# A change to a kernel

A Trainium2 kernel in raw Bass. Each change is traced through the code before it is run; then its result is given, and at the end why.

## The inputs

From the reference program:

~~~python
D_MODEL = 1024
BATCH = 1
SEQ = 256
DEPTH = 1
A_HEADS = 4
A_HEAD_DIM = 128
IDX_HEADS = 8
IDX_DIM = 64
TOPK_MAX = 256
B_HEADS = 4
B_KEY_DIM = 128
B_VAL_DIM = 128
B_CHUNK = 64
C_HEADS = 4
C_Q_RANK = 384
C_KV_RANK = 256
C_NOPE = 128
C_ROPE = 64
C_V = 128
ROPE_THETA = 10000.0
REL_BUCKETS = 32
REL_MAX_DIST = 128
D_FF = -(-8 * D_MODEL // (3 * 256)) * 256
QBLOCK = 128
EPS = 1e-6
N_BRANCH = 3
NEG_BIG = -1e30
LB_FLOOR = 1e-30
A_WIDTH = A_HEADS * A_HEAD_DIM
B_WIDTH = B_HEADS * B_VAL_DIM
C_WIDTH = C_HEADS * C_V
IN_SPLITS = (A_HEADS * A_HEAD_DIM, A_HEAD_DIM, A_HEAD_DIM,
             IDX_HEADS * IDX_DIM, IDX_DIM, IDX_HEADS,
             B_HEADS * B_KEY_DIM, B_HEADS * B_KEY_DIM,
             B_HEADS * B_VAL_DIM, B_HEADS * B_VAL_DIM,
             C_Q_RANK, C_KV_RANK, C_ROPE,
             N_BRANCH * D_MODEL)
IN_COLS = sum(IN_SPLITS)
PLE_DIM = 256
HEAD_DIM = 64
FOX_HEADS = 8
SB_HEADS = 8
FOX_WIDTH = FOX_HEADS * HEAD_DIM
D_FF_2 = 2816
def setup_inputs(seed=0):
    out = dict(first_inputs(seed))
    for name, value in second_inputs(seed + 1).items():
        if name != "x":
            out[name + "_2"] = value
    return out
def setup_inputs(seed=0):
    import zlib
    import numpy as np
    out = dict(_drawn_inputs(seed))
    spreads = {}
    factors = {'mla_q_norm': 8.0,
     'mla_kv_norm': 8.0,
     'hgrn_out_norm': 8.0,
     'attn_norm': 3.34,
     'ffn_norm': 5.05,
     'final_norm': 2.706,
     'ffn1_norm_2': 2.786,
     'forget_bias_2': 45.888,
     'q_norm_2': 8.0,
     'k_norm_2': 8.0,
     'ffn2_norm_2': 3.329,
     'ple_norm_2': 54.144}
    for name, (base, spread) in spreads.items():
        noise = np.random.default_rng([zlib.crc32(name.encode()), seed]).standard_normal(out[name].shape)
        drawn = base * np.exp(spread * noise) if base else spread * noise
        out[name] = __import__('jax').numpy.asarray(drawn.astype(out[name].dtype))
    for name, factor in factors.items():
        out[name] = (out[name] * factor).astype(out[name].dtype)
    return out
~~~

## The kernel

This version passes the check below. Parts that the changes do not touch are left out, as marked.

~~~python
from contextlib import ExitStack
import numpy as np
import concourse.bass as bass
from concourse import mybir
F32 = mybir.dt.float32
F32R = mybir.dt.float32r
I32 = mybir.dt.int32
ACT = mybir.ActivationFunctionType
ALU = mybir.AluOpType
AX = mybir.AxisListType
P = 128
T = 256
NT = T // P
# ... lines 14 to 17 left out
A_H, B_H, C_H = 4, 4, 4
# ... lines 19 to 22 left out
FOX_H, HD = 8, 64
BUCKETS, MAX_DIST = 32, 128
EPS = 1e-6
NEG = -1e30
LB_FLOOR = 1e-30
AVW = P + IDX_H
# ... lines 29 to 40 stand in the diff
             ("lb_logits", B_H), ("hgrn_out", 1), ("q_norm", 1), ("k_norm", 1)]
VEC, _at = {}, 0
for _n, _c in VEC_SIZES:
# ... lines 44 to 46 left out
def bucket_thresholds():
    exact = BUCKETS // 2
# ... lines 49 to 53 left out
def constants():
# ... lines 55 to 61 left out
    c[:, C_CM + P:C_CM + T] = np.where(col <= row, 0, np.float32(NEG))
    c[:, C_SCM + P:C_SCM + T] = np.where(col < row, 0, np.float32(NEG))
    c[:, C_S01:C_S01 + P] = 1
    c[:, C_S01 + P:C_S01 + T] = col < row
    c[:, C_TRI:C_TRI + P] = row <= col
    c[:, C_TRI + P:C_TRI + T] = 1
    for i, h in enumerate(LEVELS):
        if h == 0:
            m = row == col
# ... lines 71 to 83 stand in the diff
    c[:, C_SIGN] = np.where(r % 64 < 32, -1, 1)
    return c
def stream_plan():
    tiles, first = [], {}
    def add(name, n, cols, half):
        first[name] = len(tiles)
        tiles.extend((name, i, cols, half) for i in range(n))
# ... lines 91 to 119 left out
BLOCKS, ENDS = {}, {}
# ... lines 121 to 138 left out
        BLOCKS[name] = n
# ... lines 140 to 146 left out
def order_of_work():
    o, tile = [], [0]
    def tiles(n):
        for _ in range(n):
            o.append(("tile", tile[0]))
            tile[0] += 1
    def steps(*names):
        o.extend(("step", s) for s in names)
    def phase(name, n):
# ... lines 156 to 169 stand in the diff
    tiles(1); steps("top_d1", "decay_a", "mla_norm")
    tiles(1); steps("decay_xa", "mla_normed")
# ... lines 172 to 174 left out
    tiles(1); steps("level_x1", "level_m1", "lev0", "level_e2")
    tiles(1); steps("level_x2", "level_m2", "lev1", "level_e3")
    tiles(1); steps("level_x3", "level_m3", "dsa_s0", "lev2", "level_e4")
    tiles(1); steps("dsa_p0", "level_x4", "level_m4", "lev3", "level_e5")
# ... lines 179 to 185 left out
    tiles(1); steps("far")
# ... lines 187 to 198 left out
    tiles(1); steps("column4")
# ... lines 200 to 226 left out
def area_turns(uses):
    taken = [s for kind, s in ORDER if kind == "step" and uses(s)]
# ... lines 229 to 238 stand in the diff
def build(nc, a, out_t):
    with ExitStack() as ctx:
        sems = {}
        def S(name):
            if name not in sems:
                sems[name] = ctx.enter_context(nc.semaphore(name))
            return sems[name]
        top = [nc.sbuf_base + (-nc.sbuf_base) % 64]
        def at(name, shape, off, dt=F32):
            return nc.alloc_sbuf_tensor_at(name, [P, *shape], dt, offset=off)
        def fixed(name, shape, dt=F32):
# ... lines 250 to 257 left out
        con = fixed("con", (N_CONST,))
# ... lines 259 to 268 left out
        def arena(name, off, shape, dt=F32):
            assert off + int(np.prod(shape)) <= ARENA, name
            return at(name, shape, base + 4 * off, dt)
# ... lines 272 to 295 left out
        qn = arena("qn", 12288, (C_H, T))
        qpe = arena("qpe", 13312, (2, T))
        kn = arena("kn", 13824, (C_H, T))
# ... lines 299 to 304 left out
        bi = arena("bi", 19728, (NT, B_H * P))
        cq = arena("cq", 20752, (3, T))
        ckv = arena("ckv", 21520, (2, T))
        kpe = arena("kpe", 22032, (T,))
        cos = arena("cos", 22288, (T,))
        sin = arena("sin", 22544, (T,))
        hb = arena("hb", 22800, (B_H * T,))
        hk = arena("hk", 23824, (B_H * T,))
# ... lines 313 to 319 stand in the diff
        chosen = [arena("chosen0", 6144, (P,)), arena("chosen1", 6272, (T,))]
        posf = arena("posf", 23952, (T,))
        relb = arena("relb", 24208, (A_H,))
        zval = arena("zval", 24216, (4, A_H))
        posqf = arena("posqf", 24232, (NT, 32))
        posqi = nc.alloc_sbuf_tensor_at("posqi", [P, NT, 32], I32, offset=base + 4 * 24296)
        posi = nc.alloc_sbuf_tensor_at("posi", [P, T], I32, offset=base + 4 * 24464)
# ... lines 327 to 386 left out
        acc = [ctx.enter_context(nc.psum_tensor(f"acc{i}", [P, 512], F32)) for i in range(4)]
        area_a = ctx.enter_context(nc.psum_tensor("area_a", [P, 4, T], F32))
# ... lines 389 to 394 stand in the diff
            return slice(64 * (h % 2), 64 * (h % 2) + 64)
        HEAD_OF_SLOT = (0, 2, 1, 3)
        def heads4(v, n):
            return v.unsqueeze(1).to_broadcast([P, 4, n])
        def causal(tt, c0):
            return con[:, c0 + (P if tt == 0 else 0):c0 + T]
# ... lines 401 to 429 left out
        def freed_before(n):
            return LEFT_PSUM[n][1] - 1
# ... lines 432 to 452 stand in the diff
                sp.wait_ge(S("w_lo"), lo_needed)
                sp.dma_start(raw[:, slot, 0:n], src).then_inc(S(f"w_loaded{slot}"), 16)
            def load_run(name, count):
                g0 = FIRST[name]
                n = TILES[g0][2]
                with sp.Fori(0, count // 2) as i:
                    for j in range(2):
                        load(a[name][i * 2 + j], j, n, i * 4 + 2 * (g0 + j) - 2)
            def place_bias(tt):
                sp.wait_ge(S("bias_staged"), tt + 1)
# ... lines 463 to 467 left out
            for g, (name, i, n, _) in enumerate(TILES):
                if name[2:4] in ("gu", "dn"):
# ... lines 470 to 472 left out
                    if name == "w_gu0" and i == KF - 1:
                        sp.wait_ge(S("block_freed"), freed_before(BLOCKS["gu0"]) + 1)
                        sp.dma_start(fb[0:FOX_H, :], a["forget_bias"].rearrange("(h b) -> h b", b=1))\
                            .then_inc(S("fb_loaded"), 16)
                    if name == "w_gu2" and i == KF - 1:
                        sp.wait_ge(S("block_freed"), freed_before(BLOCKS["gu2"]) + 1)
                        sp.dma_start(praw[:], a["pT"].rearrange("k p t -> p k t")).then_inc(S("p_loaded"), 16)
# ... lines 480 to 484 left out
            for k in range(KD):
                sp.wait_ge(S("out_ready"), k + 1)
                sp.dma_start(out_t[k], x[:, k, :]).then_inc(S("stored"), 16)
            sp.wait_ge(S("stored"), 16 * KD)
        @block.tensor
        def _(pe):
            def mm(out, w, m, start, stop):
                return nc.tensor.matmul(out, w, m, start=start, stop=stop, skip_group_check=True)
# ... lines 493 to 530 left out
            def keep_warm(n, times):
                bank_free(n)
                for _ in range(times):
                    mm(acc[n % 4][:, T:2 * T], ones_row[:, 0:P], ones_row[:], True, True)
# ... lines 535 to 547 left out
            def factor_column():
# ... lines 549 to 552 left out
                m.then_inc(S("t_full"), 1)
# ... lines 554 to 557 left out
            def mixer_split(name, branch):
                if (name, branch) == ("w_up1", 1):
                    pe.wait_ge(S("hgrn_split"), 1)
                else:
                    last = {"w_up1": ("dsa_o", None, "mla_o"), "w_up2": ("fox_o1", "sb_o1")}[name][branch]
                    pe.wait_ge(S("a_freed"), TURN_A[last] + 1)
            def tile(g):
# ... lines 565 to 618 left out
                elif name == "w_fvl":
# ... lines 620 to 623 left out
                    for half in range(2):
# ... lines 625 to 631 left out
                        for k in range(2):
                            c = c0 + k * FVL + 512
                            m = one_region(acc[(n0 + 2) % 4][0:FOX_H, :], whi[:, slot, c:c + FOX_H],
                                           wlo[:, slot, c:c + FOX_H], hs[:, k0 + k, :], k0 + k == 0, k0 + k == KD - 1)
# ... lines 636 to 639 left out
                        elif (i, half) == (1, 0):
                            factor_column()
                    if i == 0:
# ... lines 643 to 649 stand in the diff
                        bank_free(n)
                        half_ready(g, b // 2)
# ... lines 652 to 704 left out
            def take(step):
                if step in TURN_A and TURN_A[step]:
                    pe.wait_ge(S("a_freed"), TURN_A[step])
                return area_a
            def take_t(step):
                if TURN_T[step]:
                    pe.wait_ge(S("t_freed"), TURN_T[step])
                return area_t
            flat = lambda v: v.rearrange("p a b -> p (a b)")
            def attend(step, pt0, pt1, value, value_block, turned, per_pair):
                have(value_block)
                pe.wait_ge(S("t_freed"), TURN_T[turned] + 1)
# ... lines 717 to 725 left out
                m.then_inc(S("a_full"), 1)
            def transposes(step, probs, tt, tag, turn):
# ... lines 728 to 733 left out
                m.then_inc(S("t_full"), 1)
            def level(step):
                lv = int(step[3:])
                pe.wait_ge(S("level_e"), lv + 1)
                o = take(step) if step in TURN_A else take_t(step)
                for h in range(B_H):
                    for tt in range(NT):
                        at_ = slice(T * h + P * tt, T * h + P * tt + P)
                        if lv == 0:
                            w, m_ = hk[:, at_], flat(bq)[:, at_]
                        else:
                            w = m_ = he[lv % 2][:, at_]
# ... lines 746 to 786 stand in the diff
                    have(BLOCKS["iq"] + 1 + 2 * hg)
                    o = take(name)
                    for j in range(4):
                        h = 4 * hg + HEAD_OF_SLOT[j]
                        m = mm(o[:, j, 0:keys(tt)], iq[cols(h), h // 2, queries(tt)], ik[cols(h), 0:keys(tt)],
                               True, True)
                    m.then_inc(S("a_full"), 1)
                elif name.startswith("dsa_s"):
# ... lines 795 to 799 left out
                    m.then_inc(S("a_full"), 1)
# ... lines 801 to 804 left out
                elif name == "mla_norm":
# ... lines 806 to 809 left out
                    m.then_inc(S("t_full"), 1)
                elif name == "rope_k":
                    have(BLOCKS["kpe_ik"])
                    o = take(name)
                    mm(o[:, 0, :], swap, kpe[:], True, True).then_inc(S("a_full"), 1)
                elif name == "rope_q":
                    have(BLOCKS["q_c"] + 5)
                    o = take(name)
                    for j in range(2):
                        m = mm(o[:, j, :], swap, qpe[:, j, :], True, True)
                    m.then_inc(S("a_full"), 1)
                elif name.startswith("mla_s"):
                    tt = int(name[5])
                    have(BLOCKS["kv_c"] + 3)
                    pe.wait_ge(S("rope_done"), 3)
# ... lines 825 to 832 stand in the diff
                elif name == "mla_o":
                    attend(name, m_pt0, m_pt1, lambda c, h: vc[:, c, P * h:P * h + P],
# ... lines 835 to 837 left out
                elif name == "far":
                    pe.wait_ge(S("level_e"), 9)
                    o = take(name)
                    for h in range(B_H):
                        m = mm(o[:, h, 0:P], he[0][:, T * h:T * h + P], he[0][:, T * h + P:T * h + T], True, True)
                    m.then_inc(S("a_full"), 1)
                elif name == "hgrn_o":
# ... lines 845 to 852 left out
                    m.then_inc(S("a_full"), 1)
                elif name == "hgrn_n":
# ... lines 855 to 858 left out
                    m.then_inc(S("t_full"), 1)
                elif name in ("norm_fq", "norm_fk"):
# ... lines 861 to 866 left out
                    m.then_inc(S("t_full"), 1)
                elif name.startswith(("fox_s", "sb_s")):
# ... lines 869 to 880 left out
                    m.then_inc(S("a_full"), 1)
# ... lines 882 to 932 left out
        def _(act):
            def fn(out, in_, f, **kw):
                return nc.scalar.activation(out, in_, f, **kw)
            def link(ins):
                link.n += 1
                ins.then_inc(S("act_step"), 1)
                act.wait_ge(S("act_step"), link.n)
            link.n = 0
            flat = lambda v: v.rearrange("p a b -> p (a b)")
# ... lines 942 to 1032 left out
            def hs_high(value_sem, value_base, src):
                for k in range(KD):
                    act.wait_ge(S(value_sem), value_base + k + 1)
                    fn(hs[:, k, 0:T], src(k), ACT.Copy).then_inc(S("hs_hi"), 1)
# ... lines 1037 to 1041 left out
            def norm(name):
# ... lines 1043 to 1049 left out
                act.wait_ge(S("t_full"), TURN_T[name] + 1)
                fn(xr[:], area_t[:, 0, :], ACT.Sqrt, scale=1.0 / D, bias=epsb[:, 0:1]).then_inc(S("t_freed"), 1)
# ... lines 1052 to 1061 left out
            def turned(step, tag, tt, pt0, pt1):
                act.wait_ge(S("t_full"), TURN_T[step] + 1)
# ... lines 1064 to 1068 left out
            def out_high(step, dst):
                act.wait_ge(S("a_full"), TURN_A[step] + 1)
                n = dst.shape[1]
                fn(dst, area_a[:, 0:n, :], ACT.Copy).then_inc(S("mix_hi"), 1)
# ... lines 1073 to 1078 left out
            def step(name):
# ... lines 1080 to 1085 left out
                elif name.startswith("idx"):
                    tt, hg = int(name[3]), int(name[4])
                    act.wait_ge(S("a_full"), TURN_A[name] + 1)
                    if tt:
                        act.wait_ge(S("scored"), 1)
                    fn(relu_l[:, 4 * hg:4 * hg + 4, 0:keys(tt)], area_a[:, :, 0:keys(tt)], ACT.Relu,
                       scale=IDX_D ** -0.5 * IDX_H ** -0.5).then_inc(S("a_freed"), 1)
# ... lines 1093 to 1098 left out
                elif name == "input_squares":
# ... lines 1100 to 1102 left out
                    fn(flat(nsq[:, 3:5, :]), flat(ckv[:, :, :]), ACT.Square).then_inc(S("mla_squares"), 1)
                elif name == "mla_norm":
                    act.wait_ge(S("t_full"), TURN_T[name] + 1)
                    for i, n in enumerate((QR, KVR)):
                        ins = fn(nrm[:, i, :], area_t[:, i, :], ACT.Ln, scale=1.0 / n, bias=epsb[:, 0:1])
                    link(ins)
                    fn(flat(nrm[:, :, :]), flat(nrm[:, :, :]), ACT.Exp, scale=-0.5).then_inc(S("t_freed"), 1)
                elif name == "mla_normed":
                    act.wait_ge(S("mla_value"), 1)
                    fn(cqs[:, :, 0:T], nval[:, 0:3, :], ACT.Copy)
                    fn(ckvs[:, :, 0:T], nval[:, 3:5, :], ACT.Copy).then_inc(S("mla_hi"), 1)
                elif name.startswith("mla_s"):
                    exps("mla", m_sc, m_p, int(name[5]), int(name[5]) + 1)
                elif name.startswith("mla_t"):
# ... lines 1117 to 1127 stand in the diff
                    fn(st[:, 44:48], st[:, 40:44], ACT.Exp).then_inc(S("lb_exp"), 1)
                elif name == "bound1":
                    act.wait_ge(S("lb_ready"), 1)
# ... lines 1131 to 1141 left out
                elif name == "decay_xc":
                    act.wait_ge(S("decay_sum"), 1)
                    fn(hk[:], flat(bf[:, :, :]), ACT.Sigmoid, scale=-1.0).then_inc(S("key_sig"), 1)
# ... lines 1145 to 1149 left out
                elif name == "hgrn_n":
                    act.wait_ge(S("t_full"), TURN_T[name] + 1)
                    rms_factor(hx[1][:], flat(area_t), P, "t_freed")
                elif name == "hgrn_gate":
                    act.wait_ge(S("copied"), LEFT_PSUM[BLOCKS["bg"] + 3][1])
                    fn(flat(bg[:, :, :]), flat(bg[:, :, :]), ACT.Silu).then_inc(S("hgrn_gate"), 1)
# ... lines 1156 to 1159 left out
                elif name == "hgrn_o":
                    act.wait_ge(S("a_full"), TURN_A[name] + 1)
                    fn(hx[0][:], flat(area_a), ACT.Square).then_inc(S("hgrn_squares"), 1)
# ... lines 1163 to 1179 left out
                elif name in ("norm_fq", "norm_fk"):
                    act.wait_ge(S("t_full"), TURN_T[name] + 1)
# ... lines 1182 to 1184 left out
                    if name == "norm_fk":
                        act.wait_ge(S("t_freed"), TURN_T[name] + 1)
                        fn(flat(n2r[:, :, :]), flat(n2r[:, :, :]), ACT.Exp, scale=-0.5).then_inc(S("head_factor"), 1)
# ... lines 1188 to 1194 left out
                elif name.startswith("sb_s"):
                    hg, tt = int(name[-2]), int(name[-1])
                    n = 2 * hg + tt + 1
                    act.wait_ge(S("a_full"), TURN_A[name] + 1)
                    ks = keys(tt)
                    fn(s_z[:, :, 0:ks], area_a[:, :, 0:ks], ACT.Copy, scale=HD ** -0.5)
                    fn(s_a[:, :, 0:ks], area_a[:, :, 0:ks], ACT.Abs, scale=HD ** -0.5).then_inc(S("a_freed"), 1)
                    act.wait_ge(S("a_freed"), TURN_A[name] + 1)
# ... lines 1203 to 1216 left out
                elif name == "split_p":
                    act.wait_ge(S("p_loaded"), 16)
                    fn(ps[:, :, 0:T], praw[:, :, :], ACT.Copy).then_inc(S("p_hi"), 1)
# ... lines 1220 to 1231 left out
        def _(dve):
            v = nc.vector
            flat = lambda w: w.rearrange("p a b -> p (a b)")
            def link(ins):
                link.n += 1
                ins.then_inc(S("dve_step"), 1)
                dve.wait_ge(S("dve_step"), link.n)
# ... lines 1239 to 1368 left out
            def hs_low(name, k, src):
                dve.wait_ge(S("hs_hi"), KD * HS_ORDER.index(name) + k + 1)
                v.tensor_tensor(hs[:, k, T:2 * T], src, hs[:, k, 0:T].bitcast(F32), ALU.subtract)\
                    .then_inc(S("hs_lo"), 1)
            def late_low(n):
                name, k = LATE_BLOCK[n]
                dve.wait_ge(S("hs_hi"), KD * HS_ORDER.index(name) + k + 1)
# ... lines 1376 to 1383 left out
            def mean_factor(name):
                if name == "norm2":
                    dve.wait_ge(S("t_full"), TURN_T[name] + 1)
# ... lines 1387 to 1390 left out
                dve.wait_ge(S("t_freed"), TURN_T[name] + 1)
# ... lines 1392 to 1409 left out
            def row_max(tag, sc, tt):
                neg, _, _ = softmax_columns(tag)
                v.tensor_reduce(neg, sc[:, :, 0:keys(tt)], AX.X, ALU.max, negate=True)\
                    .then_inc(S(f"{tag}_negmax"), 1)
            def out_low(step, dst, n_done):
                dve.wait_ge(S("mix_hi"), n_done)
                n = dst.shape[1]
                v.tensor_tensor(dst[:, :, T:2 * T], area_a[:, 0:n, :], dst[:, :, 0:T].bitcast(F32), ALU.subtract)\
# ... lines 1418 to 1433 stand in the diff
                dve.wait_ge(S("t_full"), TURN_T["drel"] + 1)
                v.tensor_tensor(zval[:, :, :], area_t[:, 0, 0:A_H].unsqueeze(1).to_broadcast([P, 4, A_H]),
                                con[:, C_BM:C_BM + 4].unsqueeze(2).to_broadcast([P, 4, A_H]), ALU.mult)\
                    .then_inc(S("t_freed"), 1)
                dve.wait_ge(S("t_freed"), TURN_T["drel"] + 1)
                hi, lo = (z[:, 28:156].rearrange("p (g c) -> p g c", c=32)[:, :, 0:A_H] for z in (zhi, zlo))
                link(v.tensor_copy(hi, zval[:, :, :]))
                v.tensor_tensor(lo, zval[:, :, :], hi.bitcast(F32), ALU.subtract).then_inc(S("drel_split"), 1)
            def top(part, tt):
# ... lines 1443 to 1445 left out
                if part == "a":
                    dve.wait_ge(S("a_freed"), TURN_A[f"idx{tt}1"] + 1)
                    dve.wait_ge(S("block_freed"), freed_before(BLOCKS["avw"]) + 2)
                    dve.wait_ge(S("masks_loaded"), 16)
                    for i in range(IDX_H):
                        into = causal(tt, C_CM) if i == 0 else sc
                        h = i // 4 * 4 + HEAD_OF_SLOT[i % 4]
                        ins = v.scalar_tensor_tensor(sc, relu_l[:, i, 0:ks], iw[:, tt, h:h + 1], into,
# ... lines 1454 to 1456 left out
                    ins.then_inc(S("scored"), 1)
# ... lines 1458 to 1481 left out
            def exponents(lv):
# ... lines 1483 to 1485 left out
                if lv < 8:
# ... lines 1487 to 1492 left out
                    if half < CHUNK:
                        ins = v.tensor_tensor(er, br, mid, ALU.subtract)
                    else:
                        ins = v.tensor_copy(er, br)
                    ins.then_inc(S("exponents"), 1)
# ... lines 1498 to 1508 left out
            def decayed(lv):
# ... lines 1510 to 1514 left out
                _, qr = level_parts(flat(bq[:, :, :]), half)
                v.tensor_tensor(el, el, kl, ALU.mult)
                v.tensor_tensor(er, er, qr, ALU.mult).then_inc(S("level_e"), 1)
            def step(name):
                if name in NORMS:
                    norm(name)
# ... lines 1521 to 1532 stand in the diff
                elif name.startswith("dsa_s"):
                    tt = int(name[5])
                    ks = keys(tt)
                    b = bias[:, :, 0:P] if tt == 0 else bias[:, :, P:P + T]
                    dve.wait_ge(S("a_full"), TURN_A[name] + 1)
                    dve.wait_ge(S("bias_placed"), 16 * 8)
                    v.scalar_tensor_tensor(d_sc[:, :, 0:ks], area_a[:, :, 0:ks], float(P) ** -0.5, b,
                                           ALU.mult, ALU.add).then_inc(S("a_freed"), 1)
                    dve.wait_ge(S("a_freed"), TURN_A[name] + 1)
# ... lines 1542 to 1554 left out
                elif name == "mla_normed":
                    dve.wait_ge(S("t_freed"), TURN_T["mla_norm"] + 1)
                    for k in range(5):
                        src = cq[:, k, :] if k < 3 else ckv[:, k - 3, :]
                        g = VEC["mla_q_norm"] + k if k < 3 else VEC["mla_kv_norm"] + k - 3
                        ins = v.scalar_tensor_tensor(nval[:, k, :], src, vec[:, g:g + 1], nrm[:, k // 3, :],
                                                     ALU.mult, ALU.mult)
                    ins.then_inc(S("mla_value"), 1)
# ... lines 1563 to 1571 left out
                elif name.startswith("mla_s"):
                    tt = int(name[5])
                    ks = keys(tt)
                    dve.wait_ge(S("a_full"), TURN_A[name] + 1)
                    v.scalar_tensor_tensor(m_sc[:, :, 0:ks], area_a[:, :, 0:ks], float(NOPE + ROPE) ** -0.5,
                                           heads4(causal(tt, C_CM), ks), ALU.mult, ALU.add)\
                        .then_inc(S("a_freed"), 1)
                    dve.wait_ge(S("a_freed"), TURN_A[name] + 1)
                    row_max("mla", m_sc, tt)
# ... lines 1581 to 1586 stand in the diff
                    dve.wait_ge(S("lb_exp"), 1)
                    link(v.reciprocal(st[:, 48:52], st[:, 44:48]))
                    link(v.tensor_tensor(st[:, 52:56], st[:, 44:48], st[:, 48:52], ALU.mult))
# ... lines 1590 to 1609 left out
                elif name.startswith("lev") and not name.startswith("level"):
                    lv = int(name[3:])
                    in_a = name in TURN_A
                    dve.wait_ge(S("a_full" if in_a else "t_full"), (TURN_A if in_a else TURN_T)[name] + 1)
# ... lines 1614 to 1616 left out
                    v.copy_predicated(out, m.to_broadcast([P, 8, P]), src)\
                        .then_inc(S("a_freed" if in_a else "t_freed"), 1)
                    dve.wait_ge(S("a_freed" if in_a else "t_freed"), (TURN_A if in_a else TURN_T)[name] + 1)
                    dve.sem_inc(S("hgrn_merged"), 1)
                elif name == "far":
                    dve.wait_ge(S("a_full"), TURN_A[name] + 1)
                    v.tensor_copy(h1[:, :, :], area_a[:, :, 0:P]).then_inc(S("a_freed"), 1)
                    dve.wait_ge(S("a_freed"), TURN_A[name] + 1)
                    dve.sem_inc(S("hgrn_merged"), 1)
                elif name == "hgrn_n":
                    dve.wait_ge(S("t_freed"), TURN_T[name] + 1)
                    g = VEC["hgrn_out"]
                    v.scalar_tensor_tensor(hx[2][:], flat(area_a), vec[:, g:g + 1], hx[1][:], ALU.mult, ALU.mult)\
                        .then_inc(S("a_freed"), 1)
                elif name == "hgrn_v":
                    dve.wait_ge(S("a_freed"), TURN_A["hgrn_o"] + 1)
                    dve.wait_ge(S("hgrn_gate"), 1)
                    v.tensor_tensor(hx[2][:], hx[2][:], flat(bg[:, :, :]), ALU.mult).then_inc(S("hgrn_value"), 1)
# ... lines 1635 to 1658 left out
                elif name.startswith("fox_s"):
                    hg, tt = int(name[-2]), int(name[-1])
                    ks = keys(tt)
                    dve.wait_ge(S("a_full"), TURN_A[name] + 1)
                    dve.wait_ge(S("fox_biased"), NT * hg + tt + 1)
                    v.scalar_tensor_tensor(f_sc[:, :, 0:ks], area_a[:, :, 0:ks], float(HD) ** -0.5,
                                           fox_bias[tt][:, 4 * hg:4 * hg + 4, :], ALU.mult, ALU.add)\
                        .then_inc(S("a_freed"), 1)
                    dve.wait_ge(S("a_freed"), TURN_A[name] + 1)
# ... lines 1668 to 1670 left out
                elif name.startswith(("fox_o", "sb_o")):
                    fox, hg = name[0] == "f", int(name[-1])
                    order = ["fox_o0", "sb_o0", "fox_o1", "sb_o1"]
                    out_low(name, osplit2[0 if fox else 1][:, 2 * hg:2 * hg + 2, :], 3 + order.index(name))
# ... lines 1675 to 1677 left out
                        v.tensor_tensor(ps[:, k, T:2 * T], praw[:, k, :], ps[:, k, 0:T].bitcast(F32), ALU.subtract)\
                            .then_inc(S("p_split"), 1)
# ... lines 1680 to 1686 stand in the diff
            def tables():
                two_pi = [6.28125, 1.9350051879882812e-03, 3.01991598196e-07]
                magic = 1.5 * 2 ** 23
                link(v.tensor_scalar(ang[:], posf[:], con[:, C_INVF:C_INVF + 1], None, ALU.mult))
# ... lines 1691 to 1704 left out
            def rotate(name, j, w, last):
                dve.wait_ge(S("a_full"), TURN_A[name] + 1)
                link(v.tensor_tensor(w, w, cos[:], ALU.mult))
                ins = v.tensor_tensor(rotated[:], area_a[:, j, :], sin[:], ALU.mult)
                if last:
                    ins.then_inc(S("a_freed"), 1)
                    dve.wait_ge(S("a_freed"), TURN_A[name] + 1)
# ... lines 1712 to 1714 left out
            def decay(part):
# ... lines 1716 to 1722 left out
                elif part == "b":
                    dve.wait_ge(S("sig_log"), 1)
                    link(v.scalar_tensor_tensor(hx[1][:], flat(bf[:, :, :]), 0.0, hx[0][:], ALU.min, ALU.subtract))
                    for h in range(B_H):
# ... lines 1727 to 1729 left out
                        ins = v.tensor_scalar(hx[0][:, s], hx[1][:, s], base_, floor, ALU.add, ALU.subtract)
                    ins.then_inc(S("decay_u"), 1)
# ... lines 1732 to 1755 left out
            v.memset(ones_row[:], 1.0).then_inc(S("ones_set"), 1)
            dve.wait_ge(S("ones_set"), 1)
# ... lines 1758 to 1767 left out
        def _(pool):
            def gated_sums(up, mixed, block0, blocks, mixed_before):
                for u in range(blocks):
                    branch, k = u // KD, u % KD
                    pool.wait_ge(S("block_freed"), freed_before(block0 + u) + 1)
                    if branch == 0:
                        pool.sem_inc(S("mixed"), 1)
# ... lines 1775 to 1778 left out
            def sum_squares(i):
                if i:
                    pool.wait_ge(S("t_full"), TURN_T[SUMMED_NORMS[i - 1]] + 1)
# ... lines 1782 to 1796 left out
            def spread_forget():
                pool.wait_ge(S("forget_sums"), 1)
                pool.dma_start(rows, negf[0:FOX_H, :]).then_inc(S("forget_out"), 16)
                pool.wait_ge(S("forget_out"), 16)
                for n in range(FOX_H):
                    h = n // 4 * 4 + HEAD_OF_SLOT[n % 4]
                    pool.dma_start(decay_of[:, n, :], rows[h].partition_broadcast(P)).then_inc(S("forget_spread"), 16)
                pool.wait_ge(S("forget_spread"), 16 * FOX_H)
                for hg in range(2):
                    for tt in range(NT):
# ... lines 1807 to 1812 stand in the diff
            sum_squares(2)
            spread_forget()
# ... lines 1815 to 1817 left out
def tiled(w, n_out):
    k, n = w.shape
# ... lines 1820 to 1828 left out
def kernel(**inputs):
# ... lines 1830 to 1834 left out
    aq, ak, av, iq, ik, iw, bq, bf, bi, bg, cq, ckv, kpe, gl = np.split(w, np.cumsum(sizes)[:-1].tolist(), axis=1)
# ... lines 1836 to 1902 left out
~~~

## The check

Each version is built for the chip and then run in the instruction-level simulator with its race detector on. The run must end, and the outputs must be finite and agree with the reference within bounds. A version can fail by a data race, a semaphore race, a deadlock, NaN or inf, wrong values, a read of memory that it has not written, or a refusal by the build. The simulator fills memory that was never written with NaN and refuses most reads of bytes that still belong to an earlier tile. The race detector takes semaphore waits and drains, with what follows from them, as order. Queue order serves between TensorE's matmuls and transposes, except in the row-tile case below; on another engine it does not order a compute instruction's write after an earlier compute instruction's read, whatever the distance. It also counts as data races, when nothing orders them, two engines on one PSUM bank and 32-partition quadrant, reads included; two matmuls from different row tiles of one tiling mode into one bank and quadrant; and two Pool instructions in which different Q7 cores both read or both write the same 16 partitions, the cores being counted from each operand's start partition. A wait on an engine's compute instruction covers its earlier compute instructions. Most reads of SBUF or PSUM bytes last written under another tensor's name are refused, padding included.

## Change 1, to the kernel above

~~~diff
--- before.py
+++ after.py
@@ -29,12 +29,11 @@
 FVL = FOX_H * HD + FOX_H
 SLOT = 4 * FVL
 ARENA = 29024
-C_ONE, C_INVF, C_SIGN, C_THR, C_BM, C_ID, C_ONE64, C_SWAP = 0, 128, 129, 130, 131, 136, 264, 392
-EARLY_CONST = 520
-C_CM, C_SCM, C_S01, C_TRI, C_LEV = 520, 776, 1032, 1288, 1544
+C_INVF, C_SIGN, C_THR, C_BM, C_DIF, FIRST_CONST = 0, 1, 2, 3, 8, 136
+C_ONE, C_ID, C_ONE64, C_SWAP, EARLY_CONST = 136, 264, 392, 520, 648
+C_CM, C_SCM, C_S01, C_TRI, C_LEV = 648, 904, 1160, 1416, 1672
 LEVELS = (0, 1, 2, 4, 8, 16, 32, 64)
-C_SEL = C_LEV + P * len(LEVELS)
-N_CONST = C_SEL + P * FOX_H
+N_CONST = C_LEV + P * len(LEVELS)
 R_DIF = 32
 VEC_SIZES = [("attn_norm", KD), ("ffn_norm", KD), ("final_norm", KD), ("ffn1_norm", KD), ("mix_norm", KD),
              ("ffn2_norm", KD), ("ple_norm", KD), ("mla_q_norm", QR // P), ("mla_kv_norm", KVR // P),
@@ -71,13 +70,11 @@
         else:
             m = (row // (2 * h) == col // (2 * h)) & (row % (2 * h) < h) & (col % (2 * h) >= h)
         c[:, C_LEV + P * i:C_LEV + P * (i + 1)] = m
-    for h in range(FOX_H):
-        c[h, C_SEL + P * h:C_SEL + P * (h + 1)] = 1
     for b in range(BUCKETS):
         for g in range(4):
-            c[R_DIF + b, C_SEL + BUCKETS * g + b] = 1
+            c[R_DIF + b, C_DIF + BUCKETS * g + b] = 1
             if b + 1 < BUCKETS:
-                c[R_DIF + b, C_SEL + BUCKETS * g + b + 1] = -1
+                c[R_DIF + b, C_DIF + BUCKETS * g + b + 1] = -1
     c[:, C_THR] = np.tile(np.array([NEG] + bucket_thresholds(), np.float32), 4)
     c[:, C_BM:C_BM + 4] = row // BUCKETS == np.arange(4)[None, :]
     c[:, C_INVF] = (10000.0 ** (-(2.0 * (r % 32)) / ROPE)).astype(np.float32)
@@ -156,14 +153,14 @@
         assert FIRST[name] == tile[0], (name, tile)
         o.append(("ffn" if "gu" in name or "dn" in name else "tiles", name))
         tile[0] += n
-    steps("norm0", "distances")
-    tiles(1); steps("bound0", "drel", "mask0")
-    tiles(1); steps("bound1", "idx00", "bias0", "mask1")
-    tiles(1); steps("idx01", "tables", "bias1", "mask2")
-    tiles(1); steps("top_a0", "idx10", "bias2", "mask3")
-    tiles(1); steps("top_b0", "idx11", "bias3")
-    tiles(1); steps("mask4", "top_c0", "bias4", "mask5")
-    tiles(1); steps("top_d0", "bias5")
+    steps("distances", "mask0", "mask2", "drel", "mask1", "norm0", "bias0", "bias1", "bias2")
+    tiles(1); steps("bound0", "mask3")
+    tiles(1); steps("bound1", "idx00", "bias3", "mask4")
+    tiles(1); steps("idx01", "tables", "mask5", "bias4")
+    tiles(1); steps("top_a0", "idx10")
+    tiles(1); steps("top_b0", "idx11", "bias5")
+    tiles(1); steps("top_c0")
+    tiles(1); steps("top_d0")
     tiles(1); steps("top_a1")
     tiles(1); steps("input_squares", "top_b1")
     tiles(1); steps("top_c1")
@@ -229,10 +226,10 @@
     return {s: n for n, s in enumerate(taken)}
 def takes_a(s):
     return (s.startswith(("idx", "rope_", "dsa_s", "dsa_o", "mla_s", "mla_o", "fox_s", "fox_o", "sb_s", "sb_o", "hgrn_o"))
-            or s in ("lev0", "far"))
+            or s in ("lev0", "far", "bias1"))
 def takes_t(s):
     return (s.startswith(("norm", "dsa_t", "mla_t", "fox_t", "sb_t", "hgrn_n"))
-            or s in ("column4", "drel", "bias1", "bias5", "mla_norm", "lev1", "lev2", "lev3", "lev4", "lev5", "lev6", "lev7"))
+            or s in ("column4", "drel", "bias5", "mla_norm", "lev1", "lev2", "lev3", "lev4", "lev5", "lev6", "lev7"))
 TURN_A, TURN_T = area_turns(takes_a), area_turns(takes_t)
 NORMS = [s for k, s in ORDER if s in [f"norm{i}" for i in range(7)]]
 LATE_NORMS = ("norm1", "norm2", "norm4", "norm5", "norm6")
@@ -313,7 +310,8 @@
         he = [arena(f"he{i}", 24848 + 1024 * i, (B_H * T,)) for i in range(2)]
         h0 = arena("h0", 26896, (B_H, T))
         h1 = arena("h1", 27920, (B_H, P))
-        mask = [arena(f"mask{i}", 2048 + 2048 * i, (2048,), F32R) for i in range(2)]
+        masks = [arena(f"mask{i}", 2048 * i, (2048,), F32R) for i in range(3)]
+        MASK_BUFFER = (1, 2, 0, 1, 2, 1)
         stage = [arena("stage0", 6656, (512,)), arena("stage1", 7168, (1024,))]
         zhi = arena("zhi", 28704, (156,), F32R)
         zlo = arena("zlo", 28864, (156,), F32R)
@@ -389,6 +387,13 @@
         area_t = ctx.enter_context(nc.psum_tensor("area_t", [P, 4, T], F32))
         def keys(tt):
             return P * (tt + 1)
+        def mask_operands(i):
+            tt = 0 if i < 2 else 1
+            ks, n = keys(tt), 2048 // keys(tt)
+            q0 = n * i if tt == 0 else n * (i - 2)
+            return (masks[MASK_BUFFER[i]][:].rearrange("p (q s) -> p q s", q=n),
+                    posf[:, 0:ks].unsqueeze(1).to_broadcast([P, n, ks]), con[:, C_THR:C_THR + 1],
+                    posqf[:, tt, q0:q0 + n].unsqueeze(2).to_broadcast([P, n, ks]), ALU.add, ALU.is_le)
         def queries(tt):
             return slice(P * tt, P * tt + P)
         def cols(h):
@@ -432,21 +437,22 @@
         block = ctx.enter_context(nc.Block())
         @block.sync
         def _(sp):
-            e = EARLY_CONST
+            f, e = FIRST_CONST, EARLY_CONST
+            sp.dma_start(con[:, 0:f], a["consts"][:, 0:f]).then_inc(S("tables_loaded"), 16)
+            sp.dma_start(relb[R_DIF:R_DIF + BUCKETS, :], a["rel_bias"].rearrange("(b h) -> b h", h=A_H))\
+                .then_inc(S("rel_loaded"), 16)
+            sp.dma_start(posi[:], a["pos"].partition_broadcast(P)).then_inc(S("pos_loaded"), 16)
+            by_group = a["pos"].rearrange("(t r q) -> r t q", t=NT, r=4)
+            for r in range(4):
+                sp.dma_start(posqi[32 * r:32 * r + 32, :, :], by_group[r].partition_broadcast(32))\
+                    .then_inc(S("pos_loaded"), 16)
             xT = a["xT"].rearrange("k p t -> p k t")
             for half in range(2):
                 c = slice(half * KD // 2, (half + 1) * KD // 2)
                 sp.dma_start(x[:, c, :], xT[:, c, :]).then_inc(S(f"x_loaded{half}"), 16)
             sp.dma_start(vec[:], a["vecs"]).then_inc(S("vec_loaded"), 16)
             sp.dma_start(raw[:, 0, 0:TILES[0][2]], a["w_projT_a"][0]).then_inc(S("w_loaded0"), 16)
-            sp.dma_start(con[:, 0:e], a["consts"][:, 0:e]).then_inc(S("con_loaded"), 16)
-            sp.dma_start(posi[:], a["pos"].partition_broadcast(P)).then_inc(S("pos_loaded"), 16)
-            by_group = a["pos"].rearrange("(t r q) -> r t q", t=NT, r=4)
-            for r in range(4):
-                sp.dma_start(posqi[32 * r:32 * r + 32, :, :], by_group[r].partition_broadcast(32))\
-                    .then_inc(S("pos_loaded"), 16)
-            sp.dma_start(relb[R_DIF:R_DIF + BUCKETS, :], a["rel_bias"].rearrange("(b h) -> b h", h=A_H))\
-                .then_inc(S("rel_loaded"), 16)
+            sp.dma_start(con[:, f:e], a["consts"][:, f:e]).then_inc(S("con_loaded"), 16)
             sp.dma_start(raw[:, 1, 0:TILES[1][2]], a["w_projT_a"][1]).then_inc(S("w_loaded1"), 16)
             sp.dma_start(con[:, e:], a["consts"][:, e:]).then_inc(S("masks_loaded"), 16)
             def load(src, slot, n, lo_needed):
@@ -643,7 +649,6 @@
                         m.then_inc(S("part_done"), 1)
                 elif name == "w_qb":
                     if i == 0:
-                        keep_warm(BLOCKS["q_c"], 9)
                         pe.wait_ge(S("mla_split"), 1)
                     for b in range(3):
                         n = BLOCKS["q_c"] + 3 * i + b
@@ -746,41 +751,43 @@
                         m = mm(o[:, h, queries(tt)], w, m_, True, True)
                 m.then_inc(S("a_full" if step in TURN_A else "t_full"), 1)
             def bias_sums(i):
-                if i in (0, 2):
-                    take_t("bias1" if i == 0 else "bias5")
                 if i == 0:
+                    take("bias1")
                     pe.wait_ge(S("drel_split"), 1)
-                pe.wait_ge(S("mask_made"), i + 1)
-                t = flat(area_t)
+                if i == 2:
+                    take_t("bias5")
+                    pe.wait_ge(S("far_mask_made"), 1)
+                else:
+                    pe.wait_ge(S("mask_made"), i + 1 if i < 2 else i)
+                t = flat(area_a if i < 2 else area_t)
                 for piece in range(4):
                     if i < 2:
                         c, bank = 4 * i + piece, 0
                     else:
                         c, bank = 2 * (i - 2) + piece // 2, piece % 2
                     out, at_ = t[:, 512 * bank:512 * bank + 512], slice(28 - 4 * c, 156 - 4 * c)
-                    m = mask[i % 2][:, 512 * piece:512 * piece + 512]
+                    m = masks[MASK_BUFFER[i]][:, 512 * piece:512 * piece + 512]
                     mm(out, zhi[:, at_], m, c == 0, False)
                     ins = mm(out, zlo[:, at_], m, False, c == 7)
-                ins.then_inc(S("t_full" if i in (1, 5) else "mask_used"), 1)
+                ins.then_inc(S({1: "a_full", 5: "t_full"}.get(i, "mask_used")), 1)
             def step(name):
                 if name == "drel":
-                    pe.wait_ge(S("masks_loaded"), 16)
+                    pe.wait_ge(S("tables_loaded"), 16)
                     pe.wait_ge(S("rel_loaded"), 16)
+                    pe.wait_ge(S("ones_set"), 1)
+                    keep_warm(BLOCKS["kpe_ik"], 5)
                     t = take_t(name)
-                    mm(t[:, 0, 0:A_H], con[R_DIF:R_DIF + BUCKETS, C_SEL:C_SEL + P], relb[R_DIF:R_DIF + BUCKETS, :],
+                    mm(t[:, 0, 0:A_H], con[R_DIF:R_DIF + BUCKETS, C_DIF:C_DIF + P], relb[R_DIF:R_DIF + BUCKETS, :],
                        True, True).then_inc(S("t_full"), 1)
                 elif name.startswith("bias"):
                     bias_sums(int(name[4:]))
                 elif name in NORMS:
                     if name == "norm0":
                         t = take_t(name)
-                        pe.wait_ge(S("ones_set"), 1)
-                        keep_warm(BLOCKS["kpe_ik"], 5)
                         for k in range(KD):
                             pe.wait_ge(S("direct_square"), k + 1)
                             m = mm(t[:, 0, :], ones_row[:, 0:P], sq[:, k, :], k == 0, k == KD - 1)
                         m.then_inc(S("t_full"), 1)
-                        keep_warm(BLOCKS["kpe_ik"], 11)
                         pe.wait_ge(S("con_loaded"), 16)
                 elif name.startswith("idx"):
                     tt, hg = int(name[3]), int(name[4])
@@ -825,8 +832,9 @@
                     o = take(name)
                     for j, h in enumerate(HEAD_OF_SLOT):
                         mm(o[:, j, 0:keys(tt)], qn[:, h, queries(tt)], kn[:, h, 0:keys(tt)], True, False)
-                        m = mm(o[:, j, 0:keys(tt)], qpe[cols(h), h // 2, queries(tt)], kpe[cols(h), 0:keys(tt)],
-                               False, True)
+                    for h in range(C_H):
+                        m = mm(o[:, HEAD_OF_SLOT.index(h), 0:keys(tt)], qpe[cols(h), h // 2, queries(tt)],
+                               kpe[cols(h), 0:keys(tt)], False, True)
                     m.then_inc(S("a_full"), 1)
                 elif name.startswith("mla_t"):
                     transposes(name, m_p, int(name[5]), "mla_probs", int(name[5]) + 1)
@@ -1117,11 +1125,15 @@
                     turned(name, "mla", int(name[5]), m_pt0, m_pt1)
                 elif name == "mla_o":
                     out_high(name, osplit[2][:, :, 0:T])
-                elif name in ("bias1", "bias5"):
+                elif name == "bias1":
+                    act.wait_ge(S("a_full"), TURN_A[name] + 1)
+                    fn(stage[0][:], flat(area_a)[:, 0:512], ACT.Copy).then_inc(S("bias_staged"), 1)
+                    act.wait_ge(S("bias_staged"), 1)
+                    act.sem_inc(S("a_freed"), 1)
+                elif name == "bias5":
                     act.wait_ge(S("t_full"), TURN_T[name] + 1)
-                    out = stage[0 if name == "bias1" else 1]
-                    fn(out[:], flat(area_t)[:, 0:out.shape[1]], ACT.Copy).then_inc(S("bias_staged"), 1)
-                    act.wait_ge(S("bias_staged"), 1 if name == "bias1" else 2)
+                    fn(stage[1][:], flat(area_t), ACT.Copy).then_inc(S("bias_staged"), 1)
+                    act.wait_ge(S("bias_staged"), 2)
                     act.sem_inc(S("t_freed"), 1)
                 elif name == "bound0":
                     act.wait_ge(S("lb_diff"), 1)
@@ -1418,16 +1430,12 @@
                     .then_inc(S("a_freed"), 1)
             def bucket_mask(i):
                 if i == 3:
-                    dve.wait_ge(S("t_full"), TURN_T["bias1"] + 1)
-                elif i >= 2:
-                    dve.wait_ge(S("mask_used"), max(i - 2, 1))
-                tt = 0 if i < 2 else 1
-                ks, n = keys(tt), 2048 // keys(tt)
-                q0 = n * i if tt == 0 else n * (i - 2)
-                v.scalar_tensor_tensor(mask[i % 2][:].rearrange("p (q s) -> p q s", q=n),
-                                       posf[:, 0:ks].unsqueeze(1).to_broadcast([P, n, ks]), con[:, C_THR:C_THR + 1],
-                                       posqf[:, tt, q0:q0 + n].unsqueeze(2).to_broadcast([P, n, ks]),
-                                       ALU.add, ALU.is_le).then_inc(S("mask_made"), 1)
+                    dve.wait_ge(S("mask_used"), 1)
+                elif i == 4:
+                    dve.wait_ge(S("a_full"), TURN_A["bias1"] + 1)
+                elif i == 5:
+                    dve.wait_ge(S("mask_used"), 3)
+                v.scalar_tensor_tensor(*mask_operands(i)).then_inc(S("mask_made"), 1)
             def bucket_steps():
                 link(v.memset(zhi[:].bitcast(F32), 0.0))
                 link(v.memset(zlo[:].bitcast(F32), 0.0))
@@ -1521,12 +1529,11 @@
                 elif name == "tables":
                     tables()
                 elif name == "distances":
-                    dve.wait_ge(S("con_loaded"), 16)
-                    norm2_gain()
+                    dve.wait_ge(S("tables_loaded"), 16)
                     distances()
                 elif name == "drel":
                     bucket_steps()
-                elif name.startswith("mask"):
+                elif name.startswith("mask") and name != "mask2":
                     bucket_mask(int(name[4:]))
                 elif name.startswith("top"):
                     top(name[4], int(name[5]))
@@ -1581,6 +1588,7 @@
                 elif name == "mla_o":
                     out_low(name, osplit[2], 2)
                 elif name == "bound0":
+                    norm2_gain()
                     lbl = vec[:, VEC["lb_logits"]:VEC["lb_logits"] + B_H]
                     v.tensor_tensor(st[:, 40:44], lbl, lbl, ALU.subtract).then_inc(S("lb_diff"), 1)
                 elif name == "bound1":
@@ -1680,7 +1688,8 @@
             def distances():
                 dve.wait_ge(S("pos_loaded"), 16 * 5)
                 link(v.tensor_copy(posf[:], posi[:]))
-                link(v.tensor_copy(posqf[:, :, :], posqi[:, :, :]))
+                v.tensor_copy(posqf[:, :, :], posqi[:, :, :]).then_inc(S("distances_ready"), 1)
+                dve.wait_ge(S("distances_ready"), 1)
             def norm2_gain():
                 g1, g2 = VEC["final_norm"], VEC["ffn1_norm"]
                 link(v.tensor_tensor(st[:, 96:96 + KD], vec[:, g1:g1 + KD], vec[:, g2:g2 + KD], ALU.mult))
@@ -1807,6 +1816,9 @@
                         h, ks = slice(4 * hg, 4 * hg + 4), keys(tt)
                         nc.gpsimd.tensor_tensor(fox_bias[tt][:, h, :], decay_of[:, h, 0:ks],
                                                 heads4(causal(tt, C_CM), ks), ALU.add).then_inc(S("fox_biased"), 1)
+            pool.wait_ge(S("distances_ready"), 1)
+            pool.wait_ge(S("tables_loaded"), 16)
+            nc.gpsimd.scalar_tensor_tensor(*mask_operands(2)).then_inc(S("far_mask_made"), 1)
             gated_sums(up1, mixed1, BLOCKS["up1"], 24, 0)
             sum_squares(0)
             sum_squares(1)
~~~

### Trace

1. The diff, hunk by hunk.
 - Constants: `con` is re-laid with tables at 0..136, early part 136..648 and masks from 648. `C_SEL` goes and `C_DIF` is new.
 - Order: `distances`, `mask0`, `mask2`, `drel` and `mask1` run before `norm0`, and `bias0..2` before the first tile.
 - Turns: `bias1` moves from `area_t` to `area_a`.
 - Buffers: three masks at arena 0, 2048 and 4096, with `MASK_BUFFER` and `mask_operands`.
 - DMA: order changed, with new semaphore `tables_loaded`.
 - PE: two `keep_warm` calls removed and one moved, `bias_sums` rewritten, `drel` waits changed, `mla_s` matmul order changed.
 - ACT: `bias1` and `bias5` split.
 - DVE: `bucket_mask` waits, `mask2` skipped, `norm2_gain` moved, `distances_ready` added.
 - Pool: makes mask 2 and increments `far_mask_made`.

2. Constant layout. The columns are INVF 0, SIGN 1, THR 2, BM 3..6, DIF 8..135, ONE 136, ID 264, ONE64 392, SWAP 520..647, CM 648, SCM 904, S01 1160, TRI 1416 and LEV 1672..2695. `C_DIF + 32*3 + 31` is 135, inside `FIRST_CONST` 136. The three DMAs 0:136, 136:648 and 648: cover everything without overlap.

3. Is each moved constant read covered? The `drel` matmul reads DIF after `tables_loaded` and `relb` after `rel_loaded`. DVE reads THR and BM after its `tables_loaded` wait in `distances`. Pool waits `tables_loaded` itself. PE still waits `con_loaded` at the end of `norm0`. The PE wait on `masks_loaded` is gone; DVE still takes it in `top("a")`. Any PE readers of TRI or S01 would be in omitted lines, so that direct edge cannot be checked.

4. `area_t` turns: drel 0, norm0 1, bias5 2. `norm0` does `take_t`, which waits `t_freed` >= 1, given by the DVE `zval` instruction. `bias2` does `take_t("bias5")`, waiting for 2, given by ACT's Sqrt in `norm0`. No other `area_t` user is placed between `bias2` and `bias5`.

5. `area_a` turns: bias1 0, idx00 1. `idx00` waits `a_freed` >= 1. ACT gives it after `a_full` >= 1 and `bias_staged` >= 1, so its read has ended. The group in bank 0 starts at c=0 and closes at c=7, over `bias0` and `bias1`, with nothing between in that area.

6. Mask buffers (1,2,0,1,2,1). DVE increments `mask_made` for masks 0,1,3,4,5 as 1,2,3,4,5. PE waits 1 and 2 for i=0,1, and 3,4,5 for i=3,4,5. `mask_used` comes from bias0, 2, 3 and 4 as 1,2,3,4. Mask 3 rewrites buffer 1 after `mask_used` >= 1 (bias0). Mask 4 rewrites buffer 2 after `a_full` >= 1 (bias1). Mask 5 rewrites buffer 1 after `mask_used` >= 3 (bias3). All three reuses are ordered.

7. Could the front of the order deadlock? DVE does distances, mask0, then `bucket_steps`, which waits for the PE `drel`. That needs two DMAs, `ones_set` (a DVE memset ahead of the order) and a free bank at the start. Mask1 follows before DVE enters norm0, so bias1 needs nothing later. Pool's mask waits only on `distances_ready` and a DMA. `mask3` needs bias0, already issued on PE. No cycle shows.

8. Pool's mask. `distances_ready` sits on the `posqf` copy, and the earlier `posf` copy was linked, so both inputs are landed. All operands are in SBUF, which suits an engine without PSUM access. The Trainium skill does not say whether GpSimd takes this two-operator form. Its output is arena 0..2048; tensors there are in omitted lines. Anything written behind a wait for the increment of `bias2`'s last matmul, or of a later PE matmul, is ordered after that read.

9. ACT and stages: `stage[1]` has 1024 elements and `flat(area_t)` 4*256 = 1024; `stage[0]` has 512 and takes one bank. `norm2_gain` now runs in `bound0`, beside another read of `vec`, still after `norm0`. The removed `keep_warm` in `w_qb` takes away one `bank_free`, and each following block calls `bank_free(n)` itself.

10. `mla_s`. Before: for each slot, `mm(... qn ..., True, False)` and at once `mm(... qpe ..., False, True)`. Now all four `qn` matmuls are issued with start=True, and the four `qpe` ones afterwards with start=False. Is there a row-tile clash? `HEAD_OF_SLOT` (0,2,1,3) puts heads 0,2 in slots 0,1 and heads 1,3 in slots 2,3. `area_a` is [P,4,256] fp32, so a slot is 1 KiB and a 2 KiB bank holds two. Bank 0 gets the `qpe` products of rows 0..63 and bank 1 those of rows 64..127, so different 64-row tiles do not meet in one bank.

11. What do the start flags do there? The Trainium skill's PSUM page says that on trn2 a matmul with the first flag clears the written bits of the whole 2 KiB bank in the quadrants it writes, and that a later matmul without it overwrites where the bit is clear. By hand for tt=0, output 128 columns, all four quadrants:
 - j=0, slot 0: clears bank 0, writes nope scores of head 0, sets bits of columns 0..127.
 - j=1, slot 1: clears all of bank 0 again, sets bits of columns 256..383. Slot 0 bits are now clear, its data still there.
 - j=2, slot 2 then j=3, slot 3: the same in bank 1, so slot 2 bits end clear.
 - h=0 `qpe`, slot 0, start=False: bits clear, so it overwrites. The `qn`·`kn` sum of head 0 is lost.
 - h=1, slot 2: overwrites, and head 1 loses its nope part.
 - h=2, slot 1, and h=3, slot 3: bits set, so they add correctly.
 For tt=1 the widths are 256 columns with the same result.

12. Does anything close this? `mm` passes `skip_group_check=True`, so the printed call asks for no group check. No matmul between restores the bits. In the old order each group finished before the next start in its bank, which kept it right. Heads 0 and 1 now score with the 64-wide rope part only, in place of a 192-wide product. The values stay finite; softmax, `mla_o` and the branch output change greatly, with norms scaled by 8.

13. Ranking. The bias rework closes in its semaphores; what remains there is unseen (the arena neighbours of buffer 0, the Pool instruction form). The `mla_s` loss is certain on every schedule and raises no error by itself. The forecast is a run that ends with finite outputs that miss the reference.

Verdict before the run: it gives wrong values (chance of passing: 4 in 100).

### Result

The version was refused by the build.

~~~text
ValueError: I-9937: Engine Pool is invalid for TensorScalarPtr instruction. Must be DVE. A scalar_tensor_tensor runs only on the Vector engine (DVE), and the compiler refuses the program. Use nc.vector.scalar_tensor_tensor
  line 1911, in kernel: build(nc, aps, out)
  line 1776, in build: @block.gpsimd
  line 1821, in _: nc.gpsimd.scalar_tensor_tensor(*mask_operands(2)).then_inc(S("far_mask_made"), 1)
~~~

## Trying a fix

Line 1821 of the message is the Pool call `nc.gpsimd.scalar_tensor_tensor(*mask_operands(2))`, which change 1 added. The build lowers it to TensorScalarPtr and accepts a `scalar_tensor_tensor` only on DVE, so it refuses the program at instruction I-9937. No other printed Pool instruction has this form. A repair has to produce mask 2 on DVE and still raise `far_mask_made`. `mask2` already stands in the order after `distances`, where both position tensors and `tables_loaded` are covered, so the DVE filter is lifted there. Step 11 also found a fault that the refusal hides: two starts share each bank in `mla_s`. Keeping the start only for even `j` lets the odd slot find clear bits and overwrite, without clearing its neighbour, and the regrouped order stays.

~~~diff
--- before.py
+++ after.py
@@ -832,5 +832,5 @@
                     o = take(name)
                     for j, h in enumerate(HEAD_OF_SLOT):
-                        mm(o[:, j, 0:keys(tt)], qn[:, h, queries(tt)], kn[:, h, 0:keys(tt)], True, False)
+                        mm(o[:, j, 0:keys(tt)], qn[:, h, queries(tt)], kn[:, h, 0:keys(tt)], j % 2 == 0, False)
                     for h in range(C_H):
                         m = mm(o[:, HEAD_OF_SLOT.index(h), 0:keys(tt)], qpe[cols(h), h // 2, queries(tt)],
@@ -1436,5 +1436,5 @@
                 elif i == 5:
                     dve.wait_ge(S("mask_used"), 3)
-                v.scalar_tensor_tensor(*mask_operands(i)).then_inc(S("mask_made"), 1)
+                v.scalar_tensor_tensor(*mask_operands(i)).then_inc(S("far_mask_made" if i == 2 else "mask_made"), 1)
             def bucket_steps():
                 link(v.memset(zhi[:].bitcast(F32), 0.0))
@@ -1534,5 +1534,5 @@
                 elif name == "drel":
                     bucket_steps()
-                elif name.startswith("mask") and name != "mask2":
+                elif name.startswith("mask"):
                     bucket_mask(int(name[4:]))
                 elif name.startswith("top"):
@@ -1817,7 +1817,4 @@
                         nc.gpsimd.tensor_tensor(fox_bias[tt][:, h, :], decay_of[:, h, 0:ks],
                                                 heads4(causal(tt, C_CM), ks), ALU.add).then_inc(S("fox_biased"), 1)
-            pool.wait_ge(S("distances_ready"), 1)
-            pool.wait_ge(S("tables_loaded"), 16)
-            nc.gpsimd.scalar_tensor_tensor(*mask_operands(2)).then_inc(S("far_mask_made"), 1)
             gated_sums(up1, mixed1, BLOCKS["up1"], 24, 0)
             sum_squares(0)
~~~

DVE accepts this form for the other five masks. `mask_made` still counts masks 0, 1, 3, 4, 5, and `far_mask_made` reaches 1 before DVE waits on PE, so no cycle arises. In `mla_s`, one start clears each bank before its two disjoint slots are filled, and every rope product then adds. The risks are left-out arena neighbours of buffer 0 and left-out readers of the reordered constants; they weigh less than the two faults closed. Chance of passing: 80 in 100.

The patched version passed the check.

The pass confirms that the build accepts mask 2 on DVE and that the patched program meets the bounds, in simulation, since it was not run on a chip. The patch cures the refusal. The message bars this instruction form on Pool, not Pool work as such, so "A repair has to produce mask 2 on DVE" said too much: DVE was the place that the message offered for the same form. The patch gives up making mask 2 on Pool beside DVE's work, but keeps the third buffer and the early `bias2`. The `mla_s` edit rests on the PSUM rule: no run tested it alone, and none showed the fault that it mends.

## Why change 1 failed

The build ties an instruction form to an engine: `scalar_tensor_tensor` is for the Vector engine alone. That rule comes from the message, and order, buffer and shape play no part in it. Before the change every printed use was `v.scalar_tensor_tensor`, `bucket_mask` included. For `mla_s` the rule is the PSUM rule of step 11; the old loop finished each head's sum before the next start in its bank.

On a chip. The build refuses this version, so no program exists and nothing reaches a chip.

The trace in hindsight. Step 8 fell short. It reached the deciding line and wrote that the operands lie in SBUF, "which suits an engine without PSUM access", then left engine support open. Operand memory was checked; the instruction's legality on Pool was never settled, and step 13 carried it only as "unseen". Step 13's forecast of a run that ends with finite, wrong outputs was false, since the build refused the version before any run.

The printed code gave a warning: every other `scalar_tensor_tensor` shown is `v.scalar_tensor_tensor`, while the Pool compute shown beside the new line is `nc.gpsimd.tensor_tensor`. That contrast does not prove the rule, but it marks the line as the one new pairing of engine and instruction, which a build meets before any value exists.

Steps 10 to 12 hold by the PSUM rule for trn2, though the unmended `mla_s` was never run.

To carry over. When a change moves an instruction to another engine, settle first whether that engine accepts that instruction form, apart from whether it can reach the operands' memory; `scalar_tensor_tensor` is accepted only on the Vector engine. A build refusal ranks ahead of any wrong value found later in the trace.
